# A change to a kernel

A Trainium2 kernel in Tile for eight cores. Each change is traced through the code before it is run; then its result is given, and at the end why.

## The inputs

From the reference program:

~~~python
D_MODEL = 1024
BATCH = 1
SEQ = 256
DEPTH = 2
ROPE_THETA = 10000.0
NORM_EPS = 1e-6
Q_BLOCK = 128
A_HEADS = 8
A_NOPE = 64
A_ROPE = 32
A_KV_RANK = 128
A_V_DIM = 64
A_SCALE = (A_NOPE + A_ROPE) ** -0.5
IDX_HEADS = 8
IDX_DIM = 64
TOPK_MAX = 256
B_HEADS = 4
B_QK_DIM = 64
B_V_DIM = 2 * B_QK_DIM
C_HEADS = 16
C_GROUPS = 4
C_HPG = C_HEADS // C_GROUPS
C_DIM = 64
CMP_LEN = 32
CMP_STRIDE = 16
CMP_HIDDEN = 128
SEL_BLOCK = 64
SEL_TOPN = 16
WINDOW = 512
C_Q_BLOCK = 16
D_FF = -(-8 * D_MODEL // (3 * 256)) * 256
EVEN_SPLITS = [A_HEADS * A_NOPE, A_HEADS * A_ROPE, A_KV_RANK, A_ROPE, IDX_HEADS * IDX_DIM, IDX_DIM, IDX_HEADS,
               B_HEADS * 2 * B_QK_DIM, B_HEADS * 2 * B_QK_DIM, B_HEADS * B_V_DIM]
EVEN_IN = sum(EVEN_SPLITS)
ODD_SPLITS = [C_HEADS * C_DIM] + [C_GROUPS * C_DIM] * 6 + [C_HEADS * 3]
ODD_IN = sum(ODD_SPLITS)
kernel_name = 'hybrid_dsa_diff_nsa_trunk'
_drawn_inputs = setup_float32
def setup_float32(seed: int = 0) -> dict:
    key = jax.random.key(0)
    k = jax.random.split(key, 19)
    n_even = (DEPTH + 1) // 2
    n_odd = DEPTH // 2
    out_gain = (2 * DEPTH) ** -0.5
    return {
        'x': jax.random.normal(k[0], (BATCH, SEQ, D_MODEL), jnp.float32),
        'norm_mix': _gain(k[1], (DEPTH, D_MODEL)),
        'norm_ffn': _gain(k[2], (DEPTH, D_MODEL)),
        'norm_final': _gain(k[3], (D_MODEL,)),
        'ev_w_in': _w(k[4], (n_even, D_MODEL, EVEN_IN), D_MODEL),
        'ev_kv_gain': _gain(k[5], (n_even, A_KV_RANK)),
        'ev_w_uk': _w(k[6], (n_even, A_HEADS, A_NOPE, A_KV_RANK), A_KV_RANK),
        'ev_w_uv': _w(k[7], (n_even, A_HEADS, A_KV_RANK, A_V_DIM), A_KV_RANK),
        'ev_lambda': 0.1 * jax.random.normal(k[8], (n_even, 4, B_QK_DIM), jnp.float32),
        'ev_subln': _gain(k[9], (n_even, B_V_DIM)),
        'ev_w_out': _w(k[10], (n_even, D_MODEL, D_MODEL), D_MODEL, out_gain),
        'od_w_in': _w(k[11], (n_odd, D_MODEL, ODD_IN), D_MODEL),
        'od_cmp_pe': 0.1 * jax.random.normal(k[12], (n_odd, 2, CMP_LEN, C_DIM), jnp.float32),
        'od_cmp_w1': _w(k[13], (n_odd, 2, CMP_LEN * C_DIM, CMP_HIDDEN), CMP_LEN * C_DIM),
        'od_cmp_w2': _w(k[14], (n_odd, 2, CMP_HIDDEN, C_DIM), CMP_HIDDEN),
        'od_w_out': _w(k[15], (n_odd, D_MODEL, D_MODEL), D_MODEL, out_gain),
        'ffn_w_gate': _w(k[16], (DEPTH, D_MODEL, D_FF), D_MODEL),
        'ffn_w_up': _w(k[17], (DEPTH, D_MODEL, D_FF), D_MODEL),
        'ffn_w_down': _w(k[18], (DEPTH, D_FF, D_MODEL), D_FF, out_gain),
    }
def setup_float32(seed=0):
    import zlib
    import numpy as np
    out = dict(_drawn_inputs(seed))
    spreads = {}
    factors = {'norm_mix': 3.728,
     'norm_ffn': 4.942,
     'norm_final': 9.046,
     'ev_kv_gain': 8.0,
     'ev_subln': 8.0,
     'od_cmp_pe': 14.114}
    for name, (base, spread) in spreads.items():
        noise = np.random.default_rng([zlib.crc32(name.encode()), seed]).standard_normal(out[name].shape)
        drawn = base * np.exp(spread * noise) if base else spread * noise
        out[name] = __import__('jax').numpy.asarray(drawn.astype(out[name].dtype))
    for name, factor in factors.items():
        out[name] = (out[name] * factor).astype(out[name].dtype)
    return out
def setup_inputs():
    return {k: jnp.asarray(v).astype(jnp.bfloat16) for k, v in setup_float32(0).items()}
~~~

## The kernel

This version passes the check below. Parts that the changes do not touch are left out, as marked.

~~~python
import math
from contextlib import ExitStack
import ml_dtypes
import numpy as np
from concourse import bass, mybir
from concourse.masks import make_identity
F32 = mybir.dt.float32
BF = mybir.dt.bfloat16
ALU = mybir.AluOpType
ACTF = mybir.ActivationFunctionType
AX = mybir.AxisListType
G8 = [list(range(8))]
HALF = (0, 1)
NEG = -1.0e30
EPS = 1e-6
FCH = ((0, 128), (128, 128), (256, 96))
def input_shard_spec():
    c8 = ("core_a", "core_b", "hbm")
    return {
        "ffn_w_gate": (None, None, c8),
        "ffn_w_up": (None, None, c8),
        "ffn_w_down": (None, c8, None),
        "ev_w_out": (None, None, c8),
        "od_w_out": (None, None, c8),
    }
def _rope_tab(d):
    inv = (10000.0 ** (-np.arange(0, d, 2, dtype=np.float32) / np.float32(d))).astype(np.float32)
    ang = (np.arange(256, dtype=np.float32)[:, None] * inv[None, :]).astype(np.float32)
    c, s = np.cos(ang), np.sin(ang)
    return np.concatenate([c, c, -s, s], axis=1).astype(np.float32)
# ... lines 31 to 66 left out
def kernel(tc, ins, outs):
    with tc.manual_schedule():
        _body(tc, ins, outs)
def _body(tc, ins, outs):
    nc = tc.nc
    out = outs[0]
    V, S, G, PE, SY = nc.vector, nc.scalar, nc.gpsimd, nc.tensor, nc.sync
# ... lines 74 to 78 left out
    with tc.sbuf_pool(name="sb", bufs=1) as pool, \
# ... lines 80 to 83 left out
        def sb(shape, dt, name, tag=None, bufs=1):
            if tag is None:
                return pool.tile(shape, dt, name=name)
            return pool.tile(shape, dt, name=name, tag=tag, bufs=bufs)
        def ps_of(p, tag):
            def f(shape, name, dt=F32):
                cnt[0] += 1
                return p.tile(shape, dt, name=f"{name}{cnt[0]}", tag=tag)
            return f
        pm, pt, pa = ps_of(pmm, "mm"), ps_of(ptr, "tr"), ps_of(pacc, "acc")
        def mm(o, l, r, start=True, stop=True):
            PE.matmul(o, l, r, start=start, stop=stop, skip_group_check=True)
        group = {}
        def open_group(dsts):
            if group:
                group["stack"].close()
            stack = ExitStack()
            cc = stack.enter_context(tc.collective(replica_groups=G8, shared_outs=[d for d in dsts], sems=len(dsts)))
            group.update(stack=stack, cc=cc, sems=iter(cc.sems))
        def exchange(dsts, srcs, **how):
            cc, sent = group["cc"], []
            for d, f in zip(dsts, srcs):
                src, sem = f(), next(group["sems"])
                sent.append((sem, cc.remote_dma_broadcast_einops(d, src, remote_sem=sem, **how), d))
            for sem, n, d in sent:
                cc.wait_inc(sem, n, acquire=[d])
        AG = dict(repeat="R p f -> S p R f")
        A2A = dict(rearrange="R p S f -> S p R f")
        recvK = sb([128, 8, 32], F32, "recvK")
# ... lines 113 to 127 left out
        gl = sb([40, 128], BF, "gl")
# ... lines 129 to 131 left out
        S.dma_start(out=x_own[0:32, :], in_=ins["x"][0, bass.ds(spid * 32, 32), :])
# ... lines 133 to 150 left out
        wK = sb([128, 8, 160], BF, "wK")
# ... lines 152 to 154 left out
        kvg = sb([32, 128], BF, "kvg")
        SY.dma_start(out=kvg[:], in_=ins["ev_kv_gain"][0:1, :].to_broadcast([32, 128]))
        wB = sb([128, 8, 384], BF, "wB")
# ... lines 158 to 169 left out
        def load_ffn(l):
            wgu = sb([128, 8, 704], BF, f"wgu{l}", "wgu")
            wg, wu = wgu[:, :, 0:352], wgu[:, :, 352:704]
            SY.dma_start(out=wg, in_=ins["ffn_w_gate"][l].rearrange("(k p) n -> p k n", p=128))
            SY.dma_start(out=wu, in_=ins["ffn_w_up"][l].rearrange("(k p) n -> p k n", p=128))
            wd = sb([128, 3, 1024], BF, f"wd{l}", "wd")
            def load_down():
                SY.dma_start(out=wd[:, 0:2, :], in_=ins["ffn_w_down"][l, 0:256, :].rearrange("(k p) n -> p k n", p=128))
                SY.dma_start(out=wd[0:96, 2, :], in_=ins["ffn_w_down"][l, 256:352, :])
            return wg, wu, wd, load_down
        idb = sb([128, 128], BF, "idb")
        make_identity(nc, idb[:])
        idf = sb([128, 128], F32, "idf")
# ... lines 183 to 192 left out
        sendR = sb([32, 8, 32], BF, "sendR")
# ... lines 194 to 210 left out
        cos32, sin32 = ropet[:, :, 128:160], ropet[:, :, 160:192]
# ... lines 212 to 217 left out
        cmq = sbt[:, 640:672].rearrange("p (t n) -> p t n", t=2)
        co64, so64, co32, so32 = pcf[:, 0:64], pcf[:, 64:128], pcf[:, 128:160], pcf[:, 160:192]
        ch64, sh64 = pcf[:, 192:256], pcf[:, 256:320]
        cbh = pcb[:, 0:256]
        cown2 = pcb[0:64, 256:384]
        open_group([recvK[:], recvQ[:], recvR[:], recvL[:], oaAll[:], obAll[:], *both("x1")])
        def warm(n):
            pw = pt([128, 512], "pw")
            for _ in range(n):
                mm(pw[:], zw[:, 0:128], zw[:])
        def rsqrt_col(dst, ss, n, eng=V):
            shp = list(dst.shape)
            tmp = pool.tile([128, shp[1]], F32, name=f"rs{cnt[0]}")
            cnt[0] += 1
            eng.tensor_scalar(tmp[0:shp[0]], ss, 1.0 / n, EPS, ALU.mult, ALU.add)
            G.tensor_tensor(dst, tmp[0:shp[0]], mhalf[0:shp[0], 0:shp[1]], ALU.pow)
        def rope_parts(u, v, src, c, s, h, eng):
            eng.tensor_tensor(u, src, c, ALU.mult)
            eng.tensor_tensor(v[:, :, 0:h], src[:, :, h:2 * h], s[:, :, 0:h], ALU.mult)
            eng.tensor_tensor(v[:, :, h:2 * h], src[:, :, 0:h], s[:, :, h:2 * h], ALU.mult)
        v4 = lambda a, n=4: a.rearrange("p (w d) -> p w d", w=n)
        warm(3)
        pgT = pa([128, 40], "pgT", BF)
        PE.transpose(pgT[:, 0:16], gl[0:16, :], idb[0:16, 0:16])
        gT = sb([128, 40], F32, "gT")
        V.tensor_copy(gT[:, 0:16], pgT[:, 0:16])
        junk = sb([128, 1024], BF, "junk")
        ssx = sb([128, 3], F32, "ssx")
        rx = sb([128, 3], F32, "rx")
        for t in HALF:
            S.activation(junk[:], x_tok[:, t, :], ACTF.Square, accum_out=ssx[:, t:t + 1])
        xhi = sb([128, 8, 256], BF, "xhi")
        xlo = sb([128, 8, 256], BF, "xlo")
        pxs = [pm([128, 2, 256], "px", BF) for _ in range(4)]
        pxo = pa([128, 8, 32], "pxo", BF)
        def px_half(t):
            for k in range(8):
                PE.transpose(pxs[k % 4][:, k // 4, t * 128:(t + 1) * 128], x_tok[:, t, k * 128:(k + 1) * 128], idb[:])
        px_half(0)
        for k in range(8):
            PE.transpose(pxo[:, k, :], x_own[0:32, k * 128:(k + 1) * 128], idb[0:32, 0:32])
        px_half(1)
        xof = sb([128, 8, 32], F32, "xof")
        xoh = sb([128, 8, 2, 32], BF, "xoh")
        V.tensor_tensor(xof[:], pxo[:], gT[:, 0:8].unsqueeze(2).to_broadcast([128, 8, 32]), ALU.mult)
        G.tensor_copy(xoh[:, :, 0, :], xof[:])
        G.tensor_tensor(xoh[:, :, 1, :], xof[:], xoh[:, :, 0, :], ALU.subtract)
        xohf = xoh[:].rearrange("p k a q -> p k (a q)")
        for k in range(8):
            px = pxs[k % 4][:, k // 4, :]
            S.activation(xhi[:, k, :], px, ACTF.Copy, scale=gT[:, k:k + 1])
            V.scalar_tensor_tensor(xlo[:, k, :], px, gT[:, k:k + 1], xhi[:, k, :], ALU.mult, ALU.subtract)
        rsqrt_col(rx[:, 0:2], ssx[:, 0:2], 1024.0, G)
        warm(5)
        pIQ = pa([128, 336], "pIQ")
        pIK = [pa([128, 64], "pIK"), pt([128, 64], "pIK")]
        pw = pt([128, 512], "pw")
        def iq_part(ks):
            for k in ks:
                for g in range(2):
                    n = 328 if g else 256
                    mm(pIQ[g * 64:g * 64 + 64, 0:n], xohf[:, k, :], wX[:, k, g * 256:g * 256 + n], start=(k == 0), stop=(k == 7))
        def ik_part(ks, hot=False):
            for k in ks:
                for t in range(2):
                    mm(pIK[t][:], xhi[:, k, t * 128:(t + 1) * 128], wX[:, k, 512:576], start=(k == 0), stop=False)
                    mm(pIK[t][:], xlo[:, k, t * 128:(t + 1) * 128], wX[:, k, 512:576], start=False, stop=(k == 7))
                if hot:
                    mm(pw[:, 0:256], zw[:, 0:128], zw[:, 0:256])
        iq_part(range(0, 4))
        ik_part(range(0, 4), True)
        iq_part(range(4, 8))
        ik_part(range(4, 8))
        uq = sb([128, 256], F32, "uq")
        vq = sb([128, 256], F32, "vq")
        rope_parts(v4(uq[:]), v4(vq[:]), v4(pIQ[:, 0:256]), co64.unsqueeze(1).to_broadcast([128, 4, 64]),
                   so64.unsqueeze(1).to_broadcast([128, 4, 64]), 32, V)
        yiw = sb([128, 8], F32, "yiw")
        yk = sb([128, 2, 64], F32, "yk")
# ... lines 297 to 299 left out
        for t in range(2):
            S.activation(yk[:, t, :], pIK[t][:], ACTF.Copy, scale=rx[:, t:t + 1])
        G.memset(yiw[0:64], 0.0)
        G.tensor_tensor(uq[:], uq[:], vq[:], ALU.add)
        S.copy(yiw[64:128, :], pIQ[64:128, 320:328])
        S.activation(junk[0:64], x_own[:], ACTF.Square, accum_out=ssx[0:64, 2:3])
        rxh = sb([128, 1], F32, "rxh")
        pq = [pm([128, 96], "pq") for _ in HALF]
        yq = sb([128, 2, 96], F32, "yq")
        def pq_part(t, ks):
            for k in ks:
                mm(pq[t][:], xhi[:, k, t * 128:(t + 1) * 128], wq[:, k, :], start=(k == 0), stop=False)
                mm(pq[t][:], xlo[:, k, t * 128:(t + 1) * 128], wq[:, k, :], start=False, stop=(k == 7))
        iqT = sb([128, 4, 32], F32, "iqT")
        rope_parts(uk[:], vk[:], yk[:], cos64, sin64, 32, V)
        V.tensor_tensor(vk2[:], vk[:].unsqueeze(2).to_broadcast([128, 2, 2, 64]), uk[:].unsqueeze(2).to_broadcast([128, 2, 2, 64]),
                        ALU.add)
        piw = pt([128, 8], "piw")
        mm(piw[:], esel4, yiw[:])
        pq_part(0, range(0, 3))
        piq = pm([128, 2, 2, 2, 32], "piq")
        for c in range(2):
            PE.transpose(piq[:, c].rearrange("p g l q -> p (g l q)"), uq[:, c * 128:(c + 1) * 128], idf[:])
        iqh = sb([128, 2, 2, 32], F32, "iqh")
        S.copy(iqh[:], piq[:, :, :, 1, :])
        S.copy(rxh[:], rx[:, bass.ds(spid % 2, 1)])
        pik = pa([128, 256], "pik")
        for t in range(2):
            PE.transpose(pik[:, t * 128:(t + 1) * 128], vk2[:, t].rearrange("p r d -> p (r d)"), idf[:])
        iwt = sb([128, 2, 8], F32, "iwt")
        V.tensor_tensor(iwt[:], piw[:].unsqueeze(1).to_broadcast([128, 2, 8]), iwm, ALU.mult)
        iwc = sb([128, 2], F32, "iwc")
        V.reduce_sum(iwc[:], iwt[:], axis=AX.X)
        V.tensor_tensor(iqT[:].rearrange("p (g c) q -> p c g q", g=2), piq[:, :, :, 0, :], iqh[:], ALU.add)
        ikT = sb([128, 256], F32, "ikT")
        S.copy(ikT[:], pik[:])
        pq_part(0, range(3, 8))
        S.activation(yq[:, 0, :], pq[0][:], ACTF.Copy, scale=rx[:, 0:1])
        prs = [pm([128, 256], "prel") for _ in range(2)]
        for r in (1, 0):
            mm(prs[r][:], iqT[r * 64:r * 64 + 64].rearrange("p j q -> p (j q)"), ikT[r * 64:r * 64 + 64, :])
        ew = sb([128, 2, 32], F32, "ew")
        rel = sb([128, 2, 256], F32, "rel")
        for r in range(2):
            V.tensor_scalar(ew[:, r, :], esel, iwc[:, r:r + 1], None, ALU.mult)
        S.activation(rel[:, 1, :], prs[1][:], ACTF.Relu)
        V.tensor_scalar(rel[:, 0, :], prs[0][:], 0.0, None, ALU.max)
        pq_part(1, range(0, 8))
        S.activation(yq[:, 1, :], pq[1][:], ACTF.Copy, scale=rx[:, 1:2])
        rsqrt_col(rx[0:64, 2:3], ssx[0:64, 2:3], 1024.0, G)
        wuk = sb([64, 128], F32, "wuk")
        G.tensor_copy(wuk[:], wukb[:])
        uQ = sb([128, 2, 32], F32, "uQ")
        vQ = sb([128, 2, 32], F32, "vQ")
        rope_parts(uQ[:], vQ[:], yq[:, :, 64:96], cos32, sin32, 16, G)
        G.tensor_tensor(vQ[:], vQ[:], uQ[:], ALU.add)
        psc = pa([64, 128], "psc")
        for r in (1, 0):
            for h in HALF:
                mm(psc[h * 32:h * 32 + 32, :], ew[:, r, :], rel[:, r, h * 128:(h + 1) * 128], start=(r == 1), stop=(r == 0))
        pg2 = pt([128, 40], "pg2", BF)
        PE.transpose(pg2[:], gl[:], idb[0:40, 0:40])
        pKo = pm([64, 160], "pKo")
        for k in range(8):
            mm(pKo[:], xohf[:, k, :], wK[:, k, :], start=(k == 0), stop=(k == 7))
        yK = sb([64, 160], F32, "yK")
        S.activation(yK[:], pKo[:], ACTF.Copy, scale=rx[0:64, 2:3])
        S.copy(gT[:, 16:40], pg2[:, 16:40])
        sc = sb([64, 128], F32, "sc")
        wk = sb([64, 128], F32, "wk")
        m8 = sb([64, 8, 8], F32, "m8")
        V.tensor_tensor(sc[:], psc[:], cown2, ALU.add)
        def topk(rounds, fill=()):
            fill = list(fill)
            for i in rounds:
                src = sc if i == 0 else wk
                V.max(m8[:, i, :], src[:])
                if fill:
                    fill.pop(0)()
                if i < 7:
                    V.match_replace(wk[:], m8[:, i, :], src[:], -3.0e38)
                if fill:
                    fill.pop(0)()
        yB = sb([128, 3, 128], F32, "yB")
        vB = sb([128, 2, 128], BF, "vB")
        uB = sb([128, 3, 128], F32, "uB")
        vBr = sb([128, 3, 128], F32, "vBr")
        def brope(i, c, s, eng):
            u, v, y = (v4(a[:, i], 2) for a in (uB, vBr, yB))
            return [lambda: eng.tensor_tensor(u, y, c, ALU.mult),
                    lambda: eng.tensor_tensor(v[:, :, 0:32], y[:, :, 32:64], s[:, :, 0:32], ALU.mult),
                    lambda: eng.tensor_tensor(v[:, :, 32:64], y[:, :, 0:32], s[:, :, 32:64], ALU.mult),
                    lambda: eng.tensor_tensor(vBr[:, i], vBr[:, i], uB[:, i], ALU.add)]
        pBq = pm([128, 128], "pBq")
        def bq(ks):
            for k in ks:
                mm(pBq[:], xhi[:, k, bass.ds(hoff, 128)], wB[:, k, 0:128], start=(k == 0), stop=False)
                mm(pBq[:], xlo[:, k, bass.ds(hoff, 128)], wB[:, k, 0:128], start=False, stop=(k == 7))
        pk32 = pa([32, 160], "pk32")
        mm(pk32[:], esel[0:64, :], yK[:])
        pqn = pt([64, 256], "pqn")
        for t in range(2):
            PE.transpose(pqn[:, t * 128:(t + 1) * 128], yq[:, t, 0:64], idf[:])
        pqr = pt([32, 256], "pqr")
        for t in range(2):
            PE.transpose(pqr[:, t * 128:(t + 1) * 128], vQ[:, t, :], idf[:])
        bq(range(0, 4))
        yk32 = sb([32, 160], F32, "yk32")
        S.copy(yk32[:], pk32[:])
        ssc = sb([32, 1], F32, "ssc")
        S.activation(junk[0:32, 0:128], yk32[:, 0:128], ACTF.Square, accum_out=ssc[:])
        qTn = sb([64, 256], F32, "qTn")
        S.copy(qTn[:], pqn[:])
        S.copy(sendR[:], pqr[:].rearrange("p (s f) -> p s f", s=8))
        kro = sb([32, 32], F32, "kro")
        krt = sb([32, 32], F32, "krt")
        rc = sb([32, 1], F32, "rc")
        rope_parts(v4(kro[:], 1), v4(krt[:], 1), v4(yk32[:, 128:160], 1), co32[0:32].unsqueeze(1), so32[0:32].unsqueeze(1), 16, G)
        rsqrt_col(rc[:], ssc[:], 128.0, G)
        G.tensor_tensor(kro[:], kro[:], krt[:], ALU.add)
        ckg = sb([32, 128], F32, "ckg")
        topk(range(0, 2), [lambda: None, lambda: None, lambda: V.tensor_tensor(ckg[:], yk32[:, 0:128], kvg[:], ALU.mult)])
        pql = pm([128, 256], "pql")
        mm(pql[:], wuk[:], qTn[:])
        bq(range(4, 8))
        ckv = sb([32, 128], F32, "ckv")
        S.activation(ckv[:], ckg[:], ACTF.Copy, scale=rc[:])
        S.copy(sendQ[:], pql[:].rearrange("p (s f) -> p s f", s=8))
        pkT = pt([128, 64], "pkT")
        PE.transpose(pkT[:, 0:32], ckv[:], idf[0:32, 0:32])
        PE.transpose(pkT[0:32, 32:64], kro[:], idf[0:32, 0:32])
        S.activation(yB[:, 2, :], pBq[:], ACTF.Copy, scale=rxh[:])
        S.copy(sendK[:], pkT[:, 0:32])
        S.copy(sendL[:], pkT[0:32, 32:64])
        lam_init = 0.8 - 0.6 * math.exp(0.0)
        lp = sb([128, 2, 64], F32, "lp")
        lv = lamb[:].rearrange("p (a b d) -> p a b d", a=2, b=2)
        G.tensor_tensor(lp[:], lv[:, :, 0, :], lv[:, :, 1, :], ALU.mult)
        exchange([recvR[:], recvQ[:]], [lambda: sendR[:], lambda: sendQ[:]], **A2A)
        exchange([recvK[:], recvL[:]], [lambda: sendK[:], lambda: sendL[:]], **AG)
        wo0 = sb([128, 8, 128], BF, "wo0")
        G.memset(wo0[0:1, 0, 0:1], 0.0)
        SY.dma_start(out=wo0[:], in_=ins["ev_w_out"][0].rearrange("(k p) n -> p k n", p=128))
        ffw0 = load_ffn(0)
        ffw0[3]()
        wod = ins["od_w_in"][0].rearrange("(k p) n -> p k n", p=128)
        w1 = sb([128, 8, 518], BF, "w1")
        cw1 = sb([128, 2, 16, 128], BF, "cw1")
        cw2 = sb([128, 2, 64], BF, "cw2")
        pel = sb([32, 128], BF, "pel")
        wo1 = sb([128, 8, 128], BF, "wo1")
        SY.dma_start(out=w1[:, :, 0:128], in_=wod[:, :, bass.ds(pid * 128, 128)])
        W1B = ((128, 1536), (192, 2048), (256, 1024), (320, 1792), (384, 2304), (448, 1280))
        def load_w1(pieces):
            for dst, o in pieces:
                G.memset(w1[0:1, 0, dst:dst + 1], 0.0)
                SY.dma_start(out=w1[:, :, dst:dst + 64], in_=wod[:, :, bass.ds(hb * 64 + o, 64)])
        def load1():
            load_w1(W1B[1:])
            SY.dma_start(out=w1[:, :, 512:518], in_=wod[:, :, bass.ds(pid * 6 + 2560, 6)])
            SY.dma_start(out=cw1[:, 0], in_=ins["od_cmp_w1"][0, 0].rearrange("(l p) e -> p l e", p=128))
            SY.dma_start(out=pel[:], in_=ins["od_cmp_pe"][0].rearrange("i (l m) d -> (i l) (m d)", m=2))
            SY.dma_start(out=cw2[:], in_=ins["od_cmp_w2"][0].rearrange("i e d -> e i d"))
        ls = sb([128, 2], F32, "ls")
        le = sb([128, 2], F32, "le")
        for i in range(2):
            S.activation(junk[:, 0:64], lp[:, i, :], ACTF.Copy, accum_out=ls[:, i:i + 1])
        S.activation(le[:], ls[:], ACTF.Exp)
        pBk = [pm([128, 128], "pBk") for _ in range(2)]
        for t in HALF:
            for k in range(8):
                mm(pBk[t][:], xhi[:, k, t * 128:(t + 1) * 128], wB[:, k, 128:256], start=(k == 0), stop=False)
                mm(pBk[t][:], xlo[:, k, t * 128:(t + 1) * 128], wB[:, k, 128:256], start=False, stop=(k == 7))
            S.activation(yB[:, t, :], pBk[t][:], ACTF.Copy, scale=rx[:, t:t + 1])
        topk(range(2, 4))
        topk(range(4, 8), brope(2, ch64.unsqueeze(1).to_broadcast([128, 2, 64]), sh64.unsqueeze(1).to_broadcast([128, 2, 64]), V))
        for f in brope(0, cos64[:, 0:1, :].to_broadcast([128, 2, 64]), sin64[:, 0:1, :].to_broadcast([128, 2, 64]), G):
            f()
        nlam = sb([128, 1], F32, "nlam")
        G.tensor_tensor(nlam[:], le[:, 1:2], le[:, 0:1], ALU.subtract)
        G.tensor_scalar(nlam[:], nlam[:], -lam_init, 0.0, ALU.add, ALU.add)
        slgf = sb([128, 128], F32, "slgf")
        G.tensor_scalar(slgf[:], slg[:], 1.0 - lam_init, 0.0, ALU.mult, ALU.add)
        def fold(w, gcol, eng, ks=range(8)):
            for k in ks:
                if eng is V:
                    V.tensor_scalar(w[:, k, :], w[:, k, :], gT[:, gcol + k:gcol + k + 1], None, ALU.mult)
                else:
                    G.tensor_scalar(w[:, k, :], w[:, k, :], gT[:, gcol + k:gcol + k + 1], 1.0, ALU.mult, ALU.mult)
        fold(ffw0[0], 16, G)
        kr = brope(1, cos64[:, 1:2, :].to_broadcast([128, 2, 64]), sin64[:, 1:2, :].to_broadcast([128, 2, 64]), V)
        mhi = m8[32:64].rearrange("p a b -> p (a b)")
        mrev = bass.AP(tensor=mhi.tensor, offset=mhi.offset + 63, ap=[list(mhi.ap[0]), [-1, 64]])
        mb = sb([32, 64], F32, "mb")
        thr = sb([64, 1], F32, "thr")
        V.tensor_copy(mb[:], mrev)
        kr[0]()
        V.tensor_tensor(mb[:], mb[:], m8[0:32].rearrange("p a b -> p (a b)"), ALU.max)
        kr[1]()
        V.tensor_reduce(mb[:, 0:1], mb[:], axis=AX.X, op=ALU.min)
        kr[2]()
        for h in HALF:
            V.tensor_scalar(thr[h * 32:h * 32 + 32], mb[:, 0:1], -1.0e29, None, ALU.max)
        kr[3]()
        for h in HALF:
            q = slice(h * 32, h * 32 + 32)
            V.tensor_scalar(biasA[q, h * 128:(h + 1) * 128], sc[q], thr[q], NEG, ALU.is_lt, ALU.mult)
        SC = 96.0 ** -0.5
        denA, mxA, nmA, rA = (sb([128, 2], F32, n) for n in ("denA", "mxA", "nmA", "rA"))
        pA = [sb([128, 256], BF, f"pA{r}") for r in range(2)]
        qlT = recvQ[:].rearrange("p h q -> p (h q)")
        qrT = recvR[:].rearrange("p h q -> p (h q)")
        def bv(t):
            ps = pm([128, 128], "pBv")
            for k in range(8):
                mm(ps[:], xhi[:, k, t * 128:(t + 1) * 128], wB[:, k, 256:384], start=(k == 0), stop=(k == 7))
            pbv.append(ps)
        pbv = []
        sB = [pm([128, 256], "sB") for _ in range(2)]
        sA = []
        for r in range(2):
            ps = pa([128, 256], "sA")
            mm(ps[:], qlT[:, r * 128:(r + 1) * 128], recvK[:], start=True, stop=False)
            sA.append(ps)
        for r in range(2):
            mm(sA[r][:], qrT[:, r * 128:(r + 1) * 128], recvL[:], start=False, stop=False)
        pqb = pt([128, 128], "pqb")
        PE.transpose(pqb[:], vBr[:, 2, :], idf[:])
        qbT = sb([128, 128], F32, "qbT")
        S.copy(qbT[:], pqb[:])
        pkb = pt([128, 256], "pkb")
        for t in range(2):
            PE.transpose(pkb[:, t * 128:(t + 1) * 128], vBr[:, t, :], idf[:])
        kbT = sb([128, 256], F32, "kbT")
        S.copy(kbT[:], pkb[:])
        ckvT = sb([128, 256], F32, "ckvT")
        S.copy(ckvT[:].rearrange("p (r q) -> p r q", r=8), recvK[:])
        for r in range(2):
            mm(sA[r][:], r4b, biasA[:], start=False, stop=True)
        for m in range(2):
            mm(sB[m][:], idb[:], cbh, start=True, stop=False)
        bv(0)
        for m in range(2):
            mm(sB[m][:], qbT[m * 64:(m + 1) * 64, :], kbT[m * 64:(m + 1) * 64, :], start=False, stop=True)
        bv(1)
        pck = pt([128, 2, 128], "pck")
        for t in range(2):
            PE.transpose(pck[:, t, :], ckvT[:, t * 128:(t + 1) * 128], idf[:])
        denB, mxB, nmB, rB = (sb([128, 2], F32, n) for n in ("denB", "mxB", "nmB", "rB"))
        pB = [sb([128, 256], BF, f"pB{m}") for m in range(2)]
        pps = [pt([128, 2, 128], "ppT", BF) for _ in range(2)]
        pTa = sb([128, 2, 2, 128], BF, "pTa")
        ckvb = sb([128, 2, 128], BF, "ckvb")
        for r in range(2):
            V.reduce_max(mxA[:, r:r + 1], sA[r][:], axis=AX.X)
            V.tensor_scalar(nmA[:, r:r + 1], mxA[:, r:r + 1], -SC, None, ALU.mult)
            S.activation(pA[r][:], sA[r][:], ACTF.Exp, scale=SC, bias=nmA[:, r:r + 1], accum_out=denA[:, r:r + 1])
        for m in range(2):
            if m == 0:
                S.activation(vB[:, 0, :], pbv[0][:], ACTF.Copy, scale=rx[:, 0:1])
            V.reduce_max(mxB[:, m:m + 1], sB[m][:], axis=AX.X)
            V.tensor_scalar(nmB[:, m:m + 1], mxB[:, m:m + 1], -0.125, None, ALU.mult)
            S.activation(pB[m][:], sB[m][:], ACTF.Exp, scale=0.125, bias=nmB[:, m:m + 1], accum_out=denB[:, m:m + 1])
            V.reciprocal(rA[:, m:m + 1], denA[:, m:m + 1])
            V.tensor_scalar(pA[m][:], pA[m][:], rA[:, m:m + 1], None, ALU.mult)
            for kt in range(2):
                PE.transpose(pps[m][:, kt, :], pA[m][:, kt * 128:(kt + 1) * 128], idb[:])
        S.activation(vB[:, 1, :], pbv[1][:], ACTF.Copy, scale=rx[:, 1:2])
        S.copy(ckvb[:], pck[:])
        S.copy(pTa[:, 0], pps[0][:])
        V.tensor_copy(pTa[:, 1], pps[1][:])
        pbt = [pa([128, 2, 128], "pbT", BF) for _ in range(2)]
        pTb = sb([128, 2, 2, 128], BF, "pTb")
        for m in range(2):
            for kt in range(2):
                PE.transpose(pbt[m][:, kt, :], pB[m][:, kt * 128:(kt + 1) * 128], idb[:])
        pol = pm([128, 256], "pol")
        for r in range(2):
            for kt in range(2):
                mm(pol[:, r * 128:(r + 1) * 128], ckvb[:, kt, :], pTa[:, r, kt, :], start=(kt == 0), stop=(kt == 1))
        S.copy(pTb[:, 0], pbt[0][:])
        V.tensor_copy(pTb[:, 1], pbt[1][:])
        pob = pm([128, 2, 128], "pob")
        for m in (1, 0):
            for kt in range(2):
                mm(pob[:, m], pTb[:, m, kt, :], vB[:, kt, :], start=(kt == 0), stop=(kt == 1))
        olT = sb([128, 256], BF, "olT")
        S.copy(olT[:], pol[:])
        rB1 = sb([128, 1], F32, "rB1")
        V.reciprocal(rB[:], denB[:])
        V.tensor_tensor(rB1[:], rB[:, 1:2], nlam[:], ALU.mult)
        ob1 = sb([128, 128], F32, "ob1")
        ob = sb([128, 128], F32, "ob")
        V.tensor_scalar(ob1[:], pob[:, 1], rB1[:], None, ALU.mult)
        V.scalar_tensor_tensor(ob[:], pob[:, 0], rB[:, 0:1], ob1[:], ALU.mult, ALU.add)
        poa = pm([128, 4, 32], "poa")
        for h in range(8):
            mm(poa[(h % 2) * 64:(h % 2) * 64 + 64, h // 2, :], wuv[:, h, :], olT[:, h * 32:(h + 1) * 32])
        oaT = sb([128, 4, 32], BF, "oaT")
        S.copy(oaT[:], poa[:])
        warm(4)
        ssb = sb([128, 1], F32, "ssb")
        S.activation(junk[:, 0:128], ob[:], ACTF.Square, accum_out=ssb[:])
        def ob_part():
            load_w1(W1B[:1])
# ... lines 605 to 609 left out
            V.tensor_scalar(obn[:], obg[:], rb[:], None, ALU.mult)
            pobT = pt([128, 128], "pobT", BF)
            PE.transpose(pobT[:], obn[:], idb[:])
            obT = sb([128, 128], BF, "obT")
            V.tensor_copy(obT[:], pobT[:])
            return obT[:]
        exchange([oaAll[:], obAll[:]], [lambda: oaT[:].rearrange("p a f -> p (a f)"), ob_part], **AG)
        pxr = pt([128, 256], "pxr", BF)
        for t in range(2):
            PE.transpose(pxr[:, t * 128:(t + 1) * 128], xoc[:, t, :], idb[:])
        xo = sb([128, 256], F32, "xo")
        S.copy(xo[:], pxr[:])
        oav = oaAll[:].rearrange("p r (a f) -> p r a f", a=4)
        fold(ffw0[1], 16, V)
        def share(name, part):
            xa = got[name]
            xf = [sb([128, 128], F32, f"{name}{t}") for t in HALF]
            def src(t):
                def f():
                    ps, res = part(t)
                    xb = sb([128, 128], BF, f"{name}b{t}")
                    V.tensor_tensor(xb[:], ps, res, ALU.add)
                    V.tensor_tensor(xf[t][:], ps, res, ALU.add)
                    return xb[:]
                return f
            exchange([a[:] for a in xa], [src(t) for t in HALF], **AG)
            return xf, xa
        def squares(name, xa, t):
            sq = sb([128, 8, 128], BF, f"{name}sq{t}", "sq", 2)
            V.tensor_tensor(sq[:, 0:5], xa[t][:, 0:5], xa[t][:, 0:5], ALU.mult)
            S.activation(sq[:, 5:8], xa[t][:, 5:8], ACTF.Square)
            return sq
        def row_rstd(name, sq, t):
            ps = pt([128, 1], f"{name}ss")
            for k in range(8):
                mm(ps[:], sq[:, k, :], onesb[:], start=(k == 0), stop=(k == 7))
            r = sb([128, 1], F32, f"{name}r{t}")
            rsqrt_col(r[:], ps[:], 1024.0)
            return r
        def ffn(l, xa, w, xres, fill, loads):
# ... lines 650 to 653 left out
            def up(t, ww, name):
                ps = pm([128, 352], name)
                for k in range(8):
                    mm(ps[:], xa[t][:, k, :], ww[:, k, :], start=(k == 0), stop=(k == 7))
                return ps
            acts = [sb([128, 352], BF, f"a{l}{t}", "aa", 2) for t in HALF]
            actT = [sb([128, 3, 128], BF, f"actT{l}{t}", f"actT{t}") for t in HALF]
            def act(t):
                sg = sb([128, 352], F32, f"sg{l}{t}", "sg", 2)
                S.activation(sg[:], pg[t][:], ACTF.Silu, scale=r[t][:])
                V.scalar_tensor_tensor(acts[t][:], pu[t][:], r[t][:], sg[:], ALU.mult, ALU.mult)
            def tr(t):
                pT = pt([128, 3, 128], "pactT", BF)
                for i, (o, n) in enumerate(FCH):
                    PE.transpose(pT[0:n, i, :], acts[t][:, o:o + n], idb[:])
                (S.copy if t else V.tensor_copy)(actT[t][:, 0:2, :], pT[:, 0:2, :])
                S.copy(actT[t][0:96, 2, :], pT[0:96, 2, :])
            pd = [sb([128, 8, 128], BF, f"pd{l}{t}", f"pd{t}") for t in HALF]
            def down(t, blocks, eng):
                n0, n1 = blocks
                ps = pm([128, n1 - n0, 128], "pdn")
                for n in range(n0, n1):
                    for i, (o, sz) in enumerate(FCH):
                        mm(ps[:, n - n0, :], wd[0:sz, i, n * 128:(n + 1) * 128], actT[t][0:sz, i, :],
                           start=(i == 0), stop=(i == 2))
                (S.copy if eng is S else V.tensor_copy)(pd[t][:, n0:n1, :], ps[:])
            pg.append(up(0, wg, "pg"))
            r.append(row_rstd(f"f{l}", sq[0], 0))
            pu.append(up(0, wu, "pu"))
            act(0)
            pg.append(up(1, wg, "pg"))
            r.append(row_rstd(f"f{l}", sq[1], 1))
            tr(0)
            pu.append(up(1, wu, "pu"))
            act(1)
            rd = got[f"rd{l}"]
            def first():
                down(0, (0, 4), V)
                tr(1)
                down(0, (4, 8), S)
                return pd[0][:]
            def second():
                down(1, (0, 4), V)
                down(1, (4, 6), S)
                down(1, (6, 8), V)
                fill()
                return pd[1][:]
            exchange([a[:] for a in rd], [first, second], **A2A)
            def part(t):
                ps = pm([128, 128], "prd")
                for c in range(8):
                    mm(ps[:], idb[:], rd[t][:, c, :], start=(c == 0), stop=(c == 7))
                return ps[:], xres(t)
            return part
        pmix = []
        def part1(t):
            if t == 0:
                for h in HALF:
                    pmix.append(pm([128, 128], "pmix"))
                    for k in range(4):
                        mm(pmix[h][:], wo0[:, k, :], oav[:, 4 * h:4 * h + 4, k, :], start=(k == 0), stop=False)
            for j in range(4):
                mm(pmix[t][:], wo0[:, 4 + j, :], obAll[:, 2 * j + t, :], start=False, stop=(j == 3))
            return pmix[t][:], xo[:, t * 128:(t + 1) * 128]
# ... lines 718 to 724 left out
        def fill0():
            pbi = pm([128, 2], "pbi")
            for i in range(2):
                for l in range(16):
                    mm(pbi[:, i:i + 1], cw1[:, i, l, :], peT[:, i * 16 + l:i * 16 + l + 1], start=(l == 0), stop=(l == 15))
            S.copy(hbias[:], pbi[:])
        def fill1():
            ppe = pt([128, 32], "ppe", BF)
            PE.transpose(ppe[:], pel[:], idb[0:32, 0:32])
            S.copy(peT[:], ppe[:])
            warm(2)
            fold(w1, 8, V, range(0, 5))
# ... lines 737 to 758 left out
        def in_proj(t, ks):
            for k in ks:
                mm(p1[t][:], x2a[t][:, k, :], w1[:, k, 0:512], start=(k == 0), stop=(k == 7))
        def gates(t):
            pg = pt([128, 6], "pgate")
            for k in range(8):
                mm(pg[:], x2a[t][:, k, :], w1[:, k, 512:518], start=(k == 0), stop=(k == 7))
            pgt.append(pg)
        def rotate(t):
            S.activation(y1[:, t, :], p1[t][:, 0:320], ACTF.Copy, scale=r1[t][:])
            y5, yr5, t5 = (a[:, t].rearrange("p (w d) -> p w d", w=5) for a in (y1, yr1, t1))
            rope_parts(t5, yr5, y5, rtb[:, t:t + 1, 0:64].to_broadcast([128, 5, 64]),
                       rtb[:, t:t + 1, 64:128].to_broadcast([128, 5, 64]), 32, V)
            V.tensor_tensor(yr1[:, t], yr1[:, t], t1[:, t], ALU.add)
            S.activation(yvc[:, t, :], p1[t][:, 448:512], ACTF.Copy, scale=r1[t][:])
            V.tensor_scalar(rh[:, t:t + 1], r1[t][:], 0.5, None, ALU.mult)
        def values(t):
            S.activation(va[:, t, :, 0:64], v4(p1[t][:, 320:448], 2), ACTF.Copy, scale=r1[t][:])
            S.activation(gt[:, t, :], pgt[t][:], ACTF.Tanh, scale=rh[:, t:t + 1])
        pTq, pTc = [], []
        def transposes(t):
            pT = pa([64, 4, 128], "pqkT", BF)
            for i in range(4):
                PE.transpose(pT[:, i, :], yr1[:, t, i * 64:(i + 1) * 64], idb[:])
            pC = pt([64, 2, 128], "pcT", BF)
            PE.transpose(pC[:, 0, :], yr1[:, t, 256:320], idb[:])
            PE.transpose(pC[:, 1, :], yvc[:, t, :], idb[:])
            pTq.append(pT)
            pTc.append(pC)
        def spread(t, eng):
            tk = slice(t * 128, (t + 1) * 128)
            cp = S.copy if eng is S else eng.tensor_copy
            cp(qa[0:64, :, tk], pTq[t][:, 0:2, :])
            cp(ka[0:64, :, tk], pTq[t][:, 2:4, :])
        def spread_c(t):
            pcv = pTc[t][:].rearrange("p i (n m) -> p i n m", m=2)
            S.copy(cT[0:64, :, t * 64:(t + 1) * 64], pcv[:, :, :, 0])
            S.copy(cT[64:128, :, t * 64:(t + 1) * 64], pcv[:, :, :, 1])
# ... lines 797 to 894 left out
        def pT1_half(h, eng):
            ppt = pt([128, 2, 2, 128], "pp1", BF)
            for b in range(2):
                for kt in range(2):
                    PE.transpose(ppt[:, b, kt, :], p1e[:, 2 * h + b, kt * 128:(kt + 1) * 128], idb[:])
            (S.copy if eng is S else V.tensor_copy)(pT1[:, 2 * h:2 * h + 2], ppt[:])
        def po1(us):
            for u in us:
                for kt in range(2):
                    mm(po[1][:, u, :], pT1[:, u, kt, :], va[:, kt, u % 2, :], start=(kt == 0), stop=(kt == 1))
# ... lines 905 to 917 left out
        def weigh(t):
            c = cfv[:, t, 1:3, :]
            pv = po[t][:].rearrange("p (h b) d -> p b h d", h=2)
            return [lambda: V.reciprocal(c, pv[:, :, :, 64]),
                    lambda: V.tensor_tensor(c, c, gv[:, t].rearrange("p h b -> p b h")[:, 1:3, :], ALU.mult),
                    lambda: V.tensor_tensor(tm[:, t, 1:3], pv[:, :, :, 0:64], c.unsqueeze(3).to_broadcast([128, 2, 2, 64]), ALU.mult)]
# ... lines 924 to 932 left out
        def o_part(t):
            pso = pm([128, 128], "pso")
            for b in ((0, 1, 2) if t else (1, 2, 0)):
                mm(pso[:], tm[:, t, b].rearrange("p h d -> p (h d)"), idb[:], start=(b == 1 - t), stop=(b == 2 * t))
            o1 = sb([128, 128], BF, f"o1{t}")
            (V.tensor_copy if t else S.copy)(o1[:], pso[:])
            return o1[:]
# ... lines 940 to 947 left out
        def part3(t):
            ps = pm([128, 128], "pm1")
            for k in range(8):
                mm(ps[:], wo1[:, k, :], o1a[t][:, k, :], start=(k == 0), stop=(k == 7))
            return ps[:], x2[t][:]
# ... lines 953 to 957 left out
        def x4_half(t):
            def f():
                ps, res = part4(t)
                xb = sb([128, 128], BF, f"x4b{t}")
                V.tensor_tensor(xb[:], ps, res, ALU.add)
                x4b.append(xb)
                return xb[:]
            return f
        def x4_squares(t):
            def f():
                sq = sb([128, 128], BF, f"x4sq{t}")
                S.activation(sq[:], x4b[t][:], ACTF.Square)
                ps = pt([128, 1], "x4ss")
                mm(ps[:], sq[:], onesb[:])
                ss = sb([128, 1], F32, f"x4s{t}")
                V.tensor_copy(ss[:], ps[:])
                return ss[:]
            return f
# ... lines 976 to 997 left out
~~~

## The check

Each version is built for the chip and then run in the instruction-level simulator with its race detector on. The run must end, and the outputs must be finite and agree with the reference within bounds. A version can fail by a data race, a semaphore race, a deadlock, NaN or inf, wrong values, a read of memory that it has not written, or a refusal by the build. The simulator fills memory that was never written with NaN and refuses most reads of bytes that still belong to an earlier tile. Tile gives a tile its slot at its first write; tiles of one tag take their slots in the order in which the code first writes them, while other ready work may be reordered; a deadlock over slots is found when the kernel is built.

## Change 1, to the kernel above

~~~diff
--- before.py
+++ after.py
@@ -344,27 +344,22 @@
             V.tensor_scalar(ew[:, r, :], esel, iwc[:, r:r + 1], None, ALU.mult)
         S.activation(rel[:, 1, :], prs[1][:], ACTF.Relu)
         V.tensor_scalar(rel[:, 0, :], prs[0][:], 0.0, None, ALU.max)
-        pq_part(1, range(0, 8))
-        S.activation(yq[:, 1, :], pq[1][:], ACTF.Copy, scale=rx[:, 1:2])
+        pKo = pm([64, 160], "pKo")
+        for k in range(8):
+            mm(pKo[:], xohf[:, k, :], wK[:, k, :], start=(k == 0), stop=(k == 7))
         rsqrt_col(rx[0:64, 2:3], ssx[0:64, 2:3], 1024.0, G)
         wuk = sb([64, 128], F32, "wuk")
         G.tensor_copy(wuk[:], wukb[:])
-        uQ = sb([128, 2, 32], F32, "uQ")
-        vQ = sb([128, 2, 32], F32, "vQ")
-        rope_parts(uQ[:], vQ[:], yq[:, :, 64:96], cos32, sin32, 16, G)
-        G.tensor_tensor(vQ[:], vQ[:], uQ[:], ALU.add)
         psc = pa([64, 128], "psc")
         for r in (1, 0):
             for h in HALF:
                 mm(psc[h * 32:h * 32 + 32, :], ew[:, r, :], rel[:, r, h * 128:(h + 1) * 128], start=(r == 1), stop=(r == 0))
-        pg2 = pt([128, 40], "pg2", BF)
-        PE.transpose(pg2[:], gl[:], idb[0:40, 0:40])
-        pKo = pm([64, 160], "pKo")
-        for k in range(8):
-            mm(pKo[:], xohf[:, k, :], wK[:, k, :], start=(k == 0), stop=(k == 7))
+        pq_part(1, range(0, 8))
         yK = sb([64, 160], F32, "yK")
         S.activation(yK[:], pKo[:], ACTF.Copy, scale=rx[0:64, 2:3])
-        S.copy(gT[:, 16:40], pg2[:, 16:40])
+        S.activation(yq[:, 1, :], pq[1][:], ACTF.Copy, scale=rx[:, 1:2])
+        uQ = sb([128, 2, 32], F32, "uQ")
+        vQ = sb([128, 2, 32], F32, "vQ")
         sc = sb([64, 128], F32, "sc")
         wk = sb([64, 128], F32, "wk")
         m8 = sb([64, 8, 8], F32, "m8")
@@ -395,50 +390,59 @@
             for k in ks:
                 mm(pBq[:], xhi[:, k, bass.ds(hoff, 128)], wB[:, k, 0:128], start=(k == 0), stop=False)
                 mm(pBq[:], xlo[:, k, bass.ds(hoff, 128)], wB[:, k, 0:128], start=False, stop=(k == 7))
+        yqr, c32, s32 = yq[:, :, 64:96], cos32, sin32
+        yk32 = sb([32, 160], F32, "yk32")
+        ckg = sb([32, 128], F32, "ckg")
+        topk(range(0, 4), [lambda: None, lambda: None,
+                           lambda: V.tensor_tensor(uQ[:], yqr, c32, ALU.mult),
+                           lambda: V.tensor_tensor(vQ[:, :, 0:16], yqr[:, :, 16:32], s32[:, :, 0:16], ALU.mult),
+                           lambda: V.tensor_tensor(vQ[:, :, 16:32], yqr[:, :, 0:16], s32[:, :, 16:32], ALU.mult),
+                           lambda: V.tensor_tensor(vQ[:], vQ[:], uQ[:], ALU.add),
+                           lambda: V.tensor_tensor(ckg[:], yk32[:, 0:128], kvg[:], ALU.mult)])
         pk32 = pa([32, 160], "pk32")
         mm(pk32[:], esel[0:64, :], yK[:])
         pqn = pt([64, 256], "pqn")
         for t in range(2):
             PE.transpose(pqn[:, t * 128:(t + 1) * 128], yq[:, t, 0:64], idf[:])
-        pqr = pt([32, 256], "pqr")
-        for t in range(2):
-            PE.transpose(pqr[:, t * 128:(t + 1) * 128], vQ[:, t, :], idf[:])
         bq(range(0, 4))
-        yk32 = sb([32, 160], F32, "yk32")
         S.copy(yk32[:], pk32[:])
         ssc = sb([32, 1], F32, "ssc")
         S.activation(junk[0:32, 0:128], yk32[:, 0:128], ACTF.Square, accum_out=ssc[:])
         qTn = sb([64, 256], F32, "qTn")
         S.copy(qTn[:], pqn[:])
-        S.copy(sendR[:], pqr[:].rearrange("p (s f) -> p s f", s=8))
+        pql = pm([128, 256], "pql")
+        mm(pql[:], wuk[:], qTn[:])
+        pqr = pt([32, 256], "pqr")
+        for t in range(2):
+            PE.transpose(pqr[:, t * 128:(t + 1) * 128], vQ[:, t, :], idf[:])
+        bq(range(4, 8))
         kro = sb([32, 32], F32, "kro")
         krt = sb([32, 32], F32, "krt")
         rc = sb([32, 1], F32, "rc")
-        rope_parts(v4(kro[:], 1), v4(krt[:], 1), v4(yk32[:, 128:160], 1), co32[0:32].unsqueeze(1), so32[0:32].unsqueeze(1), 16, G)
+        ykr, ck, sk = yk32[:, 128:160], co32[0:32], so32[0:32]
+        G.tensor_tensor(kro[:], ykr, ck, ALU.mult)
+        G.tensor_tensor(krt[:, 0:16], ykr[:, 16:32], sk[:, 0:16], ALU.mult)
         rsqrt_col(rc[:], ssc[:], 128.0, G)
+        G.tensor_tensor(krt[:, 16:32], ykr[:, 0:16], sk[:, 16:32], ALU.mult)
         G.tensor_tensor(kro[:], kro[:], krt[:], ALU.add)
-        ckg = sb([32, 128], F32, "ckg")
-        topk(range(0, 2), [lambda: None, lambda: None, lambda: V.tensor_tensor(ckg[:], yk32[:, 0:128], kvg[:], ALU.mult)])
-        pql = pm([128, 256], "pql")
-        mm(pql[:], wuk[:], qTn[:])
-        bq(range(4, 8))
         ckv = sb([32, 128], F32, "ckv")
         S.activation(ckv[:], ckg[:], ACTF.Copy, scale=rc[:])
+        S.copy(sendR[:], pqr[:].rearrange("p (s f) -> p s f", s=8))
         S.copy(sendQ[:], pql[:].rearrange("p (s f) -> p s f", s=8))
         pkT = pt([128, 64], "pkT")
         PE.transpose(pkT[:, 0:32], ckv[:], idf[0:32, 0:32])
         PE.transpose(pkT[0:32, 32:64], kro[:], idf[0:32, 0:32])
-        S.activation(yB[:, 2, :], pBq[:], ACTF.Copy, scale=rxh[:])
         S.copy(sendK[:], pkT[:, 0:32])
         S.copy(sendL[:], pkT[0:32, 32:64])
+        S.activation(yB[:, 2, :], pBq[:], ACTF.Copy, scale=rxh[:])
         lam_init = 0.8 - 0.6 * math.exp(0.0)
         lp = sb([128, 2, 64], F32, "lp")
         lv = lamb[:].rearrange("p (a b d) -> p a b d", a=2, b=2)
-        G.tensor_tensor(lp[:], lv[:, :, 0, :], lv[:, :, 1, :], ALU.mult)
         exchange([recvR[:], recvQ[:]], [lambda: sendR[:], lambda: sendQ[:]], **A2A)
         exchange([recvK[:], recvL[:]], [lambda: sendK[:], lambda: sendL[:]], **AG)
         wo0 = sb([128, 8, 128], BF, "wo0")
         G.memset(wo0[0:1, 0, 0:1], 0.0)
+        G.tensor_tensor(lp[:], lv[:, :, 0, :], lv[:, :, 1, :], ALU.mult)
         SY.dma_start(out=wo0[:], in_=ins["ev_w_out"][0].rearrange("(k p) n -> p k n", p=128))
         ffw0 = load_ffn(0)
         ffw0[3]()
@@ -462,17 +466,28 @@
             SY.dma_start(out=cw2[:], in_=ins["od_cmp_w2"][0].rearrange("i e d -> e i d"))
         ls = sb([128, 2], F32, "ls")
         le = sb([128, 2], F32, "le")
-        for i in range(2):
-            S.activation(junk[:, 0:64], lp[:, i, :], ACTF.Copy, accum_out=ls[:, i:i + 1])
-        S.activation(le[:], ls[:], ACTF.Exp)
         pBk = [pm([128, 128], "pBk") for _ in range(2)]
+        pbv = [pm([128, 128], "pBv") for _ in range(2)]
+        def bv(t):
+            for k in range(8):
+                mm(pbv[t][:], xhi[:, k, t * 128:(t + 1) * 128], wB[:, k, 256:384], start=(k == 0), stop=(k == 7))
+            S.activation(vB[:, t, :], pbv[t][:], ACTF.Copy, scale=rx[:, t:t + 1])
         for t in HALF:
             for k in range(8):
                 mm(pBk[t][:], xhi[:, k, t * 128:(t + 1) * 128], wB[:, k, 128:256], start=(k == 0), stop=False)
                 mm(pBk[t][:], xlo[:, k, t * 128:(t + 1) * 128], wB[:, k, 128:256], start=False, stop=(k == 7))
             S.activation(yB[:, t, :], pBk[t][:], ACTF.Copy, scale=rx[:, t:t + 1])
-        topk(range(2, 4))
-        topk(range(4, 8), brope(2, ch64.unsqueeze(1).to_broadcast([128, 2, 64]), sh64.unsqueeze(1).to_broadcast([128, 2, 64]), V))
+            if t == 0:
+                pg2 = pt([128, 40], "pg2", BF)
+                PE.transpose(pg2[:], gl[:], idb[0:40, 0:40])
+                S.copy(gT[:, 16:40], pg2[:, 16:40])
+                for i in range(2):
+                    S.activation(junk[:, 0:64], lp[:, i, :], ACTF.Copy, accum_out=ls[:, i:i + 1])
+                S.activation(le[:], ls[:], ACTF.Exp)
+        bv(0)
+        bv(1)
+        topk(range(4, 5))
+        topk(range(5, 8), [lambda: None] + brope(2, ch64.unsqueeze(1).to_broadcast([128, 2, 64]), sh64.unsqueeze(1).to_broadcast([128, 2, 64]), V))
         for f in brope(0, cos64[:, 0:1, :].to_broadcast([128, 2, 64]), sin64[:, 0:1, :].to_broadcast([128, 2, 64]), G):
             f()
         nlam = sb([128, 1], F32, "nlam")
@@ -493,36 +508,39 @@
         mb = sb([32, 64], F32, "mb")
         thr = sb([64, 1], F32, "thr")
         V.tensor_copy(mb[:], mrev)
+        V.tensor_tensor(mb[:], mb[:], m8[0:32].rearrange("p a b -> p (a b)"), ALU.max)
         kr[0]()
-        V.tensor_tensor(mb[:], mb[:], m8[0:32].rearrange("p a b -> p (a b)"), ALU.max)
+        V.tensor_reduce(mb[:, 0:1], mb[:], axis=AX.X, op=ALU.min)
         kr[1]()
-        V.tensor_reduce(mb[:, 0:1], mb[:], axis=AX.X, op=ALU.min)
-        kr[2]()
         for h in HALF:
             V.tensor_scalar(thr[h * 32:h * 32 + 32], mb[:, 0:1], -1.0e29, None, ALU.max)
-        kr[3]()
+        kr[2]()
         for h in HALF:
             q = slice(h * 32, h * 32 + 32)
             V.tensor_scalar(biasA[q, h * 128:(h + 1) * 128], sc[q], thr[q], NEG, ALU.is_lt, ALU.mult)
+        kr[3]()
         SC = 96.0 ** -0.5
         denA, mxA, nmA, rA = (sb([128, 2], F32, n) for n in ("denA", "mxA", "nmA", "rA"))
         pA = [sb([128, 256], BF, f"pA{r}") for r in range(2)]
         qlT = recvQ[:].rearrange("p h q -> p (h q)")
         qrT = recvR[:].rearrange("p h q -> p (h q)")
-        def bv(t):
-            ps = pm([128, 128], "pBv")
-            for k in range(8):
-                mm(ps[:], xhi[:, k, t * 128:(t + 1) * 128], wB[:, k, 256:384], start=(k == 0), stop=(k == 7))
-            pbv.append(ps)
-        pbv = []
         sB = [pm([128, 256], "sB") for _ in range(2)]
         sA = []
         for r in range(2):
             ps = pa([128, 256], "sA")
             mm(ps[:], qlT[:, r * 128:(r + 1) * 128], recvK[:], start=True, stop=False)
             sA.append(ps)
+        ckvT = sb([128, 256], F32, "ckvT")
+        S.copy(ckvT[:].rearrange("p (r q) -> p r q", r=8), recvK[:])
         for r in range(2):
             mm(sA[r][:], qrT[:, r * 128:(r + 1) * 128], recvL[:], start=False, stop=False)
+        for m in range(2):
+            mm(sB[m][:], idb[:], cbh, start=True, stop=False)
+        pck = pt([128, 2, 128], "pck")
+        for t in range(2):
+            PE.transpose(pck[:, t, :], ckvT[:, t * 128:(t + 1) * 128], idf[:])
+        ckvb = sb([128, 2, 128], BF, "ckvb")
+        S.copy(ckvb[:], pck[:])
         pqb = pt([128, 128], "pqb")
         PE.transpose(pqb[:], vBr[:, 2, :], idf[:])
         qbT = sb([128, 128], F32, "qbT")
@@ -532,55 +550,46 @@
             PE.transpose(pkb[:, t * 128:(t + 1) * 128], vBr[:, t, :], idf[:])
         kbT = sb([128, 256], F32, "kbT")
         S.copy(kbT[:], pkb[:])
-        ckvT = sb([128, 256], F32, "ckvT")
-        S.copy(ckvT[:].rearrange("p (r q) -> p r q", r=8), recvK[:])
         for r in range(2):
             mm(sA[r][:], r4b, biasA[:], start=False, stop=True)
         for m in range(2):
-            mm(sB[m][:], idb[:], cbh, start=True, stop=False)
-        bv(0)
-        for m in range(2):
             mm(sB[m][:], qbT[m * 64:(m + 1) * 64, :], kbT[m * 64:(m + 1) * 64, :], start=False, stop=True)
-        bv(1)
-        pck = pt([128, 2, 128], "pck")
-        for t in range(2):
-            PE.transpose(pck[:, t, :], ckvT[:, t * 128:(t + 1) * 128], idf[:])
         denB, mxB, nmB, rB = (sb([128, 2], F32, n) for n in ("denB", "mxB", "nmB", "rB"))
         pB = [sb([128, 256], BF, f"pB{m}") for m in range(2)]
         pps = [pt([128, 2, 128], "ppT", BF) for _ in range(2)]
         pTa = sb([128, 2, 2, 128], BF, "pTa")
-        ckvb = sb([128, 2, 128], BF, "ckvb")
         for r in range(2):
             V.reduce_max(mxA[:, r:r + 1], sA[r][:], axis=AX.X)
             V.tensor_scalar(nmA[:, r:r + 1], mxA[:, r:r + 1], -SC, None, ALU.mult)
             S.activation(pA[r][:], sA[r][:], ACTF.Exp, scale=SC, bias=nmA[:, r:r + 1], accum_out=denA[:, r:r + 1])
-        for m in range(2):
-            if m == 0:
-                S.activation(vB[:, 0, :], pbv[0][:], ACTF.Copy, scale=rx[:, 0:1])
+        pbt = [pa([128, 2, 128], "pbT", BF) for _ in range(2)]
+        pTb = sb([128, 2, 2, 128], BF, "pTb")
+        def max_b(m):
             V.reduce_max(mxB[:, m:m + 1], sB[m][:], axis=AX.X)
             V.tensor_scalar(nmB[:, m:m + 1], mxB[:, m:m + 1], -0.125, None, ALU.mult)
             S.activation(pB[m][:], sB[m][:], ACTF.Exp, scale=0.125, bias=nmB[:, m:m + 1], accum_out=denB[:, m:m + 1])
+        def norm_a(m):
             V.reciprocal(rA[:, m:m + 1], denA[:, m:m + 1])
             V.tensor_scalar(pA[m][:], pA[m][:], rA[:, m:m + 1], None, ALU.mult)
             for kt in range(2):
                 PE.transpose(pps[m][:, kt, :], pA[m][:, kt * 128:(kt + 1) * 128], idb[:])
-        S.activation(vB[:, 1, :], pbv[1][:], ACTF.Copy, scale=rx[:, 1:2])
-        S.copy(ckvb[:], pck[:])
-        S.copy(pTa[:, 0], pps[0][:])
-        V.tensor_copy(pTa[:, 1], pps[1][:])
-        pbt = [pa([128, 2, 128], "pbT", BF) for _ in range(2)]
-        pTb = sb([128, 2, 2, 128], BF, "pTb")
+        max_b(0)
+        norm_a(0)
+        max_b(1)
+        norm_a(1)
         for m in range(2):
             for kt in range(2):
                 PE.transpose(pbt[m][:, kt, :], pB[m][:, kt * 128:(kt + 1) * 128], idb[:])
+        V.tensor_copy(pTa[:, 0], pps[0][:])
+        S.copy(pTa[:, 1], pps[1][:])
+        V.tensor_copy(pTb[:, 0], pbt[0][:])
+        S.copy(pTb[:, 1], pbt[1][:])
         pol = pm([128, 256], "pol")
         for r in range(2):
             for kt in range(2):
                 mm(pol[:, r * 128:(r + 1) * 128], ckvb[:, kt, :], pTa[:, r, kt, :], start=(kt == 0), stop=(kt == 1))
-        S.copy(pTb[:, 0], pbt[0][:])
-        V.tensor_copy(pTb[:, 1], pbt[1][:])
         pob = pm([128, 2, 128], "pob")
-        for m in (1, 0):
+        for m in (0, 1):
             for kt in range(2):
                 mm(pob[:, m], pTb[:, m, kt, :], vB[:, kt, :], start=(kt == 0), stop=(kt == 1))
         olT = sb([128, 256], BF, "olT")
~~~

### Trace

1. Hunks in order.
 - Hunk 1: `pKo` (tag "mm") is now filled before `pq_part(1, ...)`. `yK` and `yq[:, 1]` are evacuated back to back. The GpSimd rope into `uQ`/`vQ` is removed, and so is the early `pg2` (tag "tr").
 - Hunk 2: `topk(range(0, 4), [...])` moves above `pk32` and carries seven fills: two empty, four for the rope of `uQ`/`vQ`, and one writing `ckg`. `yk32` and `ckg` are declared above it. `pql` now comes before `pqr`. The k rope is written out on GpSimd. `yB[:, 2]` and `lp` move later.
 - Hunk 3: `pbv` becomes two "mm" tiles, evacuated to `vB` inside `bv`. `pg2`, `ls` and `le` move into the `t == 0` trip. The top-k split becomes 0-3, 4, 5-7.
 - Hunk 4: `kr[...]` is interleaved differently with the threshold. `ckvT`, `pck` and `ckvb` move earlier.
 - Hunk 5: `max_b`/`norm_a` are split out, the evacuating engines are swapped, and `pob` runs in order 0, 1.

2. Hunk 1, "mm" slots. Could filling `pKo` before `pq[1]` strand a slot? First writes now run `pq[0]`, `piq`, `prs[1]`, `prs[0]`, `pKo`, `pq[1]`. The pool lines are left out, but `pxs` holds four tiles of this tag at once, so at least four slots exist. With four, `pKo` and `pq[1]` take the slots of `pq[0]` and `piq`; the last reader of `pq[0]`, `S.activation(yq[:, 0, :], pq[0][:], ...)`, is already issued. The readers of `piq` are the `iqh` copy and the `iqT` add, both earlier. Neither waits on a later instruction, so the order closes.

3. Hunk 1, `yK`. It reads `rx[0:64, 2:3]`, written by `rsqrt_col(rx[0:64, 2:3], ...)`, which still stands above it. `yq[:, 1]` reads `rx[:, 1:2]`, written far above. Both reads are fed.

4. Hunk 2, the rope moved to VectorE. Do the fills read written bytes? `yqr` is `yq[:, :, 64:96]`. Both halves of `yq` are written before `topk` is called. For fills 2 to 5, `uQ` gets y·c, `vQ[:, :, 0:16]` gets y[16:32]·s[0:16], `vQ[:, :, 16:32]` gets y[0:16]·s[16:32], and then `vQ` gets `vQ + uQ`. That equals the body of `rope_parts` with h = 16 plus the removed GpSimd add. All operands are in SBUF and start at partition 0, so nothing is wrong with them.

5. Hunk 2, when each fill runs. `topk` is unchanged: it calls `fill.pop(0)()` on the spot, so each lambda emits its instruction while `topk` is being called. By hand:
 - i = 0: `V.max` from `sc`, fill 0 (empty), `match_replace`, fill 1 (empty).
 - i = 1: `V.max`, fill 2 (`uQ`), `match_replace`, fill 3 (`vQ` low half).
 - i = 2: `V.max`, fill 4 (`vQ` high half), `match_replace`, fill 5 (the add).
 - i = 3: `V.max`, fill 6 (`ckg`), `match_replace`, list empty.
 
 So seven of eight places are used and the `ckg` multiply is emitted inside round 3, before `topk` returns.

6. Who has written `yk32` by then? Fill 6 is `V.tensor_tensor(ckg[:], yk32[:, 0:128], kvg[:], ALU.mult)`. Above it stands only `yk32 = sb([32, 160], F32, "yk32")`, a declaration. The sole printed write is `S.copy(yk32[:], pk32[:])`, which follows the `topk` call, after `mm(pk32[:], esel[0:64, :], yK[:])`, the `pqn` transposes and `bq(range(0, 4))`. Before the change the order was copy first, `topk` second.

 Could the later copy still feed the multiply? Dependencies are built from accesses as the code issues them. A read followed by a write is a write-after-read, so any edge between the two makes the ScalarE copy wait for the VectorE multiply, not the reverse. No printed line makes VectorE wait for the copy. Nor can a left-out line supply the data: `yk32` is a new untagged tile declared a few lines above, and every line from there to `topk` is printed.

7. What the read meets. `yk32` gets its slot at its first write, which has not been issued when `ckg` is formed. The bytes are therefore either without a slot, never written, or another tile's. If the multiply ran on never-written bytes, NaN would go through `ckg` into `ckv` by `S.activation(ckv[:], ckg[:], ACTF.Copy, scale=rc[:])`, then `pkT`, `sendK`, and by the exchange every core's `recvK`. The unwritten read comes first in that chain.

8. Hunk 2, remainder. The k rope reads `yk32[:, 128:160]` after the copy and its halves match h = 16. `pqr` reads `vQ` after fill 5. The "tr" order is `pqn`, `pqr`, `pkT`. The `qTn` copy out of `pqn` is issued before `pqr`, and the `sendR` copy before `pkT`, so no cycle appears. `lp` is written before the `ls` activations.

9. Hunk 3. `gT[:, 16:40]` is written in the `t == 0` trip, before `fold(ffw0[0], 16, G)` reads columns 16 on. `pBk` and `pbv` make four "mm" tiles in first-write order, each evacuated right after its matmuls. `topk(range(5, 8), ...)` has five fills in six places, so all four `brope` pieces run, and `vBr[:, 2]` is complete before `pqb`. Round 4 reads `wk`, left by round 3.

10. Hunk 4. `kr[3]` now follows `biasA`, but still precedes the `pkb` transposes that read `vBr[:, 1]`. `ckvT` reads `recvK`, already awaited in `exchange`. The early `start=True` of each `sB` tile opens it once, and the later product adds with `start=False`. That is sound.

11. Hunk 5. `pbt` needs both `sA` tiles released; their last readers are the `pA` activations, issued earlier. In `pob`, m = 0 finishes both kt steps before m = 1 opens. The Trainium skill's PSUM page says a first matmul clears the bits over the bank but not the data, so the finished half stays intact.

12. Weighing. One fault stands: `ckg` reads `yk32` before its only write, in the code's own order, on every core and every schedule. NaN downstream would be a consequence met later. The other moves close. The forecast is a refused read of unwritten memory at the `ckg` multiply in round 3 of the top-k.

Verdict before the run: it reads memory that it has not written, or goes out of bounds (chance of passing: 4 in 100).

### Result

The version read memory that it had not written, or went out of bounds.

~~~text
concourse.bass_interp.WorkerFailure: Worker process crashed during simulation: 1 (exit code 1), 2 (exit code 1), 3 (exit code 1), 4 (exit code 1), 5 (exit code 1), 6 (exit code 1), 7 (exit code 1), 8 (exit code 1)
Worker 1 raised RuntimeError: Attempt to read data for sbuf tensor yk32_469 (id: 99) accessed memory that's uninitialized
(The other workers' errors are in this exception's `raised`, and on stderr.)
~~~

## Trying a fix

Step 6 found this fault. The message's `yk32_469` is the `yk32` tile that fill 6 reads in round 3, before `S.copy(yk32[:], pk32[:])`; all eight workers exited, and the quoted error is worker 1's. Moving the whole `topk(range(0, 4), ...)` call below that copy keeps each engine's sequence.

~~~diff
--- before.py
+++ after.py
@@ -394,10 +394,4 @@
         yk32 = sb([32, 160], F32, "yk32")
         ckg = sb([32, 128], F32, "ckg")
-        topk(range(0, 4), [lambda: None, lambda: None,
-                           lambda: V.tensor_tensor(uQ[:], yqr, c32, ALU.mult),
-                           lambda: V.tensor_tensor(vQ[:, :, 0:16], yqr[:, :, 16:32], s32[:, :, 0:16], ALU.mult),
-                           lambda: V.tensor_tensor(vQ[:, :, 16:32], yqr[:, :, 0:16], s32[:, :, 16:32], ALU.mult),
-                           lambda: V.tensor_tensor(vQ[:], vQ[:], uQ[:], ALU.add),
-                           lambda: V.tensor_tensor(ckg[:], yk32[:, 0:128], kvg[:], ALU.mult)])
         pk32 = pa([32, 160], "pk32")
         mm(pk32[:], esel[0:64, :], yK[:])
@@ -407,4 +401,10 @@
         bq(range(0, 4))
         S.copy(yk32[:], pk32[:])
+        topk(range(0, 4), [lambda: None, lambda: None,
+                           lambda: V.tensor_tensor(uQ[:], yqr, c32, ALU.mult),
+                           lambda: V.tensor_tensor(vQ[:, :, 0:16], yqr[:, :, 16:32], s32[:, :, 0:16], ALU.mult),
+                           lambda: V.tensor_tensor(vQ[:, :, 16:32], yqr[:, :, 0:16], s32[:, :, 16:32], ALU.mult),
+                           lambda: V.tensor_tensor(vQ[:], vQ[:], uQ[:], ALU.add),
+                           lambda: V.tensor_tensor(ckg[:], yk32[:, 0:128], kvg[:], ALU.mult)])
         ssc = sb([32, 1], F32, "ssc")
         S.activation(junk[0:32, 0:128], yk32[:, 0:128], ACTF.Square, accum_out=ssc[:])
~~~

The multiply now follows the copy, so it waits for written bytes. The copy needs `pk32` and `yK`, neither of which needs the top-k. The crossed lines hold no VectorE instruction, and the first reader of `vQ`, `pqr`, still follows the four rope fills, so no cycle is added. Tile count and space stay unchanged. The remaining risk is a fault in the later hunks that this one hid. Chance of passing: 90 in 100.

The patched version passed the check.

The run confirms that, with the `topk(range(0, 4), ...)` call below the copy, the version passes, so no hidden fault shows in the simulator; the patched version was not run on a chip. The patch cures the fault. No engine's sequence changes and no part of the change is given up. The five hunks passed together, so none is proven alone.

## Why change 1 failed

The deciding rule comes from the code's issue order, and the failed run agrees: a read issued before the tensor's only write gets no data from it, because a later write can only be ordered after the read. Before the change, the copy into `yk32` stood above the `topk` call.

A chip would be harmed too (not run there): `ckg` feeds `ckv`, `sendK` and every core's `recvK`, so values formed from leftover SBUF bytes would replace the latent keys and values.

The trace in hindsight. The forecast was right, and step 6 decided it. Step 5's count holds on recount: seven fills in eight places. Step 9's five fills in six places also holds. Step 2 rests partly on left-out pool lines: it infers at least four "mm" slots from `pxs` and works the order with four. The patched version keeps the moves of steps 2, 3 and 8 to 11 and passed, which settles their doubts for the simulator only. The trace named no second fault, and none appeared.

To carry over. When a helper that calls its lambdas as it issues instructions is moved up, list every buffer each lambda reads and check that the write it needs is still issued before that read, either above the call or by an earlier instruction of the call itself, as the fills that write `uQ` and `vQ` are; a declaration supplies no data.
